# A change to a kernel

A Trainium2 kernel in Tile for eight cores. Each change is traced through the code before it is run; then its result is given, and at the end why.

## The inputs

From the reference program:

~~~python
D_MODEL = 2048
BATCH = 1
SEQ = 256
DEPTH = 1
H_A = 8
KV_A = 2
HPG_A = H_A // KV_A
HD_A = 128
L_CMP = 32
STRIDE_CMP = 16
L_SEL = 64
N_SEL = 8
WIN_A = 512
H_B = 8
KV_B = 2
HPG_B = H_B // KV_B
HD_B = 64
WIN_B = 128
H_C = 4
HD_C = 128
BLK_C = 256
TOPK_C = 3
Q_BLOCK = 128
GATHER_CHUNK = 64
N_GROUPS = 4
EXP_PER_GROUP = 8
N_EXPERTS = N_GROUPS * EXP_PER_GROUP
D_EXPERT = 256
TOPK_EXPERT = 2
LN_EPS = 1e-5
NEG_INF = -1e30
Q_A_W = H_A * HD_A
KV_A_W = 3 * 2 * KV_A * HD_A
GATE_A_W = 3 * H_A
Q_B_W = H_B * HD_B
KV_B_W = KV_B * HD_B
C_W = H_C * HD_C
MERGE_W = 3 * D_MODEL
IN_WIDTHS = (Q_A_W, KV_A_W, GATE_A_W, Q_B_W, KV_B_W, KV_B_W, C_W, C_W, C_W, MERGE_W)
D_IN = sum(IN_WIDTHS)
kernel_name = 'hybrid_nsa_swa_moba_hmoe'
~~~

The reference program's inputs, by name, type and shape, before any split over the cores:

~~~text
x: bfloat16 [1, 256, 2048]
w_in: bfloat16 [1, 2048, 11032]
nsa_cmp_pos: bfloat16 [1, 2, 32, 128]
nsa_cmp_w: bfloat16 [1, 2, 32, 128, 128]
sink_b: bfloat16 [1, 8]
w_br_a: bfloat16 [1, 1024, 2048]
w_br_b: bfloat16 [1, 512, 2048]
w_br_c: bfloat16 [1, 512, 2048]
w_out: bfloat16 [1, 2048, 2048]
ln1_g: bfloat16 [1, 2048]
ln1_b: bfloat16 [1, 2048]
w_group: bfloat16 [1, 2048, 4]
b_group: bfloat16 [1, 4]
w_router: bfloat16 [1, 2048, 32]
b_router: bfloat16 [1, 32]
w_gate: bfloat16 [1, 32, 2048, 256]
w_up: bfloat16 [1, 32, 2048, 256]
w_down: bfloat16 [1, 32, 256, 2048]
ln2_g: bfloat16 [1, 2048]
ln2_b: bfloat16 [1, 2048]
~~~

## The kernel

This version passes the check below. Parts that the changes do not touch are left out, as marked.

~~~python
import contextlib
import numpy as np
import ml_dtypes
from concourse import mybir
import concourse.bass as bass
BF = mybir.dt.bfloat16
F32 = mybir.dt.float32
ACT = mybir.ActivationFunctionType
ALU = mybir.AluOpType
AX = mybir.AxisListType
ds = bass.ds
CORES = ("core_a", "core_b", "hbm")
G8 = [list(range(8))]
ALPHA = 2.0 ** 0.25
EPS = 1e-5
NEG = -1e30
CAP = 64
WBUFS = 12
INF = 4
ENGS = [mybir.EngineType.PE, mybir.EngineType.Activation, mybir.EngineType.DVE, mybir.EngineType.Pool, mybir.EngineType.SP]
BIAS_W = 128 + 256 + 15 + 15 + 256 + 256
def input_shard_spec():
    return {
        "w_br_a": (None, None, CORES),
        "w_br_b": (None, None, CORES),
        "w_br_c": (None, None, CORES),
        "w_out": (None, CORES, None),
        "w_gate": (None, CORES, None, None),
        "w_up": (None, CORES, None, None),
        "w_down": (None, CORES, None, None),
    }
# ... lines 32 to 51 left out
def _const_table():
    i = np.arange(128)
    r, c = i[:, None], i[None, :]
    return np.concatenate(
        [np.eye(128), np.tile(np.repeat(np.arange(CAP), 4)[None, :], (128, 1)), (r < c % 32) & (r < 32), (r < 32) & (c >= 0), r == c // 32], 1
    ).astype(np.float32).astype(ml_dtypes.bfloat16)
def _f32_table():
    i = np.arange(128)
    same = (i[:, None] % 32 == i[None, :] % 32) / 2048.0
    return np.concatenate([np.eye(128), same], 1).astype(np.float32)
def _index_table():
    out = np.zeros((8, 16), np.int32)
    out[:, 0] = [1536, 1792, 2048, 2304, 1024, 1280, 768, 3096]
    out[:, 1] = [2584, 2968, 0, 384, 3352, 3736, 4120, 4504]
    out[:, 2] = [2 + 16, 2 + 16, 2 + 16, 3 + 16, 3 + 16, 3 + 16, 12, 13]
    for pid in range(8):
        for r in range(8):
            m3 = 3 if pid in (2, 3) else 0
            out[pid, 3 + r] = ((pid + r // 2) & (3 - m3)) + (m3 & (r % 3))
    return out
def _scale_table():
    out = np.ones((8, 128, 8), np.float32)
    a, b = 128.0 ** -0.5, 0.125
    for core, scales in {6: {0: a, 1: a}, 0: {2: b, 3: b, 4: b}, 1: {2: b}, 2: {2: a, 3: a, 4: a}, 3: {2: a, 3: a, 4: a},
                         4: {2: a, 3: a, 4: a}, 5: {2: a}}.items():
        for j, v in scales.items():
            out[core, :, j] = v
    out[:, :, 5] = np.arange(128) >= 31
    return out
def kernel(tc, ins, outs):
    nc = tc.nc
    SYNC = mybir.DependencyInfo(mybir.DependencyClass.Sync, mybir.DependencyReason.DATA)
# ... lines 84 to 88 left out
    with contextlib.ExitStack() as es:
        wp = es.enter_context(tc.sbuf_pool(name="wp", bufs=WBUFS))
        one = es.enter_context(tc.sbuf_pool(name="one", bufs=1))
        psp = es.enter_context(tc.psum_pool(name="psp", bufs=8))
        def bank(name, shape, dt=F32):
            return psp.tile(shape, dt, name=name, tag="bank")
        def wtile(name, shape):
            return wp.tile(shape, BF, name=name, tag="w")
        stream = []
        tiny = []
        def wload(out, in_, inflight=3):
            if tiny:
                tload(*tiny.pop(0))
            d = nc.sync.dma_start(out=out, in_=in_)
            if len(stream) >= inflight:
                tc.add_manual_dep(d.ins, stream[-inflight].ins.name, SYNC, reason="pace")
            stream.append(d)
            return d
        def sload(out, in_):
            nc.scalar.dma_start(out=out, in_=in_)
        def tload(out, in_):
            nc.sync.dma_start(out=out, in_=in_)
        xn = one.tile([128, 2, 2048], BF, name="xn", tag="N")
        xv = ins["x"][0].rearrange("(c p) d -> p c d", p=128)
        cb = one.tile([128, 512 + 4 * CAP], BF, name="cb")
# ... lines 114 to 119 left out
        sc = one.tile([128, 8], F32, name="sc")
        class Regs:
            def __init__(self, eng):
                self.pid = eng.partition_id()
                self.made = {}
            def __getattr__(self, k):
                if k not in self.made:
                    sa, pid = nc.s_assert_within, self.pid
                    self.made[k] = {
                        "grp": lambda: sa(pid >> 2, 0, 1),
                        "hlf": lambda: sa(pid >> 1, 0, 3),
                        "par": lambda: sa(pid & 1, 0, 1),
                        "six": lambda: sa((self.hlf + 1) >> 2, 0, 1),
                        "two": lambda: sa((self.hlf + 3) >> 2, 0, 1),
                        "mid": lambda: sa((self.hlf & 1) - self.six, 0, 1),
                        "third": lambda: sa((pid * 11) >> 5, 0, 2),
                    }[k]()
                return self.made[k]
        def late_sc():
            nc.scalar.dma_start(out=sc[:], in_=sc_d[ds(Regs(nc.scalar).pid, 1), :, :].rearrange("a p f -> p (a f)"))
        rok = sc[:, 5:6]
        def table(eng, pid_, col, lo, hi):
            return eng.value_load(tab_d[ds(pid_, 1), col:col + 1], min_val=lo, max_val=hi)
        rs = Regs(nc.sync)
        pid = rs.pid
        col_a = table(nc.sync, pid, 0, 0, 3096)
        col_b = table(nc.sync, pid, 1, 0, 4504)
        wv = ins["w_in"][0].rearrange("(k p) c -> p k c", p=128)
        wia = wtile("wia", [128, 16, 256])
        for q in range(4):
            wload(wia[:, 4 * q:4 * q + 4], wv[:, 4 * q:4 * q + 4, ds(col_a, 256)], 5)
        wib = []
        for q in range(2):
            t = wtile(f"wib{q}", [128, 8, 384])
            for hf in range(2):
                kk = 8 * q + 4 * hf
                wload(t[:, 4 * hf:4 * hf + 4], wv[:, kk:kk + 4, ds(col_b, 384)], INF)
            wib.append(t)
        cw = one.tile([128, 2, 4, 128], BF, name="cw", tag="s4")
        for kv in range(2):
            wload(cw[:, kv], ins["nsa_cmp_w"][0, kv].rearrange("l d e -> d l e")[:, ds(pid * 4, 4), :], INF)
        cp8 = one.tile([8, 128], BF, name="cp8")
        for kv in range(2):
            tload(cp8[kv * 4:kv * 4 + 4, :], ins["nsa_cmp_pos"][0, kv][ds(pid * 4, 4), :])
        def wquarter(t, v, n=16):
            for q in range(0, n, 4):
                wload(t[:, q:q + 4], v[:, q:q + 4], INF)
        wmg = []
        def load_mg(i):
            t = wtile(f"wmg{i}", [128, 16, 256])
            for q in range(0, 16, 4):
                wload(t[:, q:q + 4], wv[:, q:q + 4, ds(4888 + i * 2048 + pid * 256, 256)], INF)
            wmg.append(t)
        load_mg(0)
        bias = one.tile([128, BIAS_W], BF, name="bias", tag="s6")
        wload(bias[:], bias_d[ds(pid, 1), :, :].rearrange("a p f -> p (a f)"), INF)
        b_n0, b_n1 = bias[:, 0:128], bias[:, 128:384]
        b_c = [bias[:, 384:399], bias[:, 399:414]]
        b_b1, b_cc = bias[:, 414:670], bias[:, 670:926]
        wga = one.tile([128, 16, 24], BF, name="wga")
        wload(wga[:], wv[:, :, 2560:2584], INF)
        snk = one.tile([128, 8], BF, name="snk")
        tload(snk[:], ins["sink_b"][0:1, :].partition_broadcast(128))
        tload(cb[:, 128:], cb_d[:, 128:])
        xo = one.tile([128, 512], BF, name="xo")
        lnr = one.tile([4, 4, 512], BF, name="lnr", tag="s7")
        rb = one.tile([128, 36], BF, name="rb")
        for q in range(4):
            tiny.append((xo[32 * q:32 * q + 32, :], ins["x"][0][ds(pid * 32, 32), q * 512:(q + 1) * 512]))
        for i, nm in enumerate(("ln1_g", "ln1_b", "ln2_g", "ln2_b")):
            tiny.append((lnr[:, i], ins[nm][0].rearrange("(q f) -> q f", q=4)))
        tiny.append((rb[:, 0:4], ins["b_group"][0:1, :].partition_broadcast(128)))
        tiny.append((rb[:, 4:36], ins["b_router"][0:1, :].partition_broadcast(128)))
        load_mg(1)
        load_mg(2)
        wbab = wtile("wbab", [128, 16, 256])
        wba, wbb = wbab[:, 0:8], wbab[0:64, 8:16]
        wquarter(wba, ins["w_br_a"][0].rearrange("(k p) c -> p k c", p=128), 8)
        wload(wbb, ins["w_br_b"][0].rearrange("(k p) c -> p k c", p=64), INF)
        wbc = one.tile([128, 4, 256], BF, name="wbc")
        wload(wbc[:], ins["w_br_c"][0].rearrange("(k p) c -> p k c", p=128), INF)
        wo = wtile("wo", [128, 2, 2048])
        wov = ins["w_out"][0].rearrange("(k p) c -> p k c", p=128)
        for hf in range(4):
            wload(wo[:, hf // 2, hf % 2 * 1024:hf % 2 * 1024 + 1024], wov[:, hf // 2, hf % 2 * 1024:hf % 2 * 1024 + 1024], INF)
        cf = one.tile([128, 256], F32, name="cf")
        wload(cf[:], cf_d[:, :], INF)
        idf, blk = cf[:, 0:128], cf[:, 128:256]
        wrf = one.tile([128, 8, 2, 32], BF, name="wrf")
        wload(wrf[:], ins["w_router"][0].rearrange("(c p j) e -> p c j e", p=128, j=2), INF)
        wgf = one.tile([128, 8, 2, 4], BF, name="wgf")
        wload(wgf[:], ins["w_group"][0].rearrange("(c p j) e -> p c j e", p=128, j=2), INF)
        wg, wu, wd = [None] * 4, [None] * 4, [None] * 4
        for e in range(4):
# ... lines 214 to 219 left out
        for h in range(2):
            for e in range(4):
                v = ins["w_down"][0, e].rearrange("(k p) (q h c) -> p k q h c", p=128, q=4, h=2)
                for f in range(2):
                    wload(wd[e][:, f, :, h], v[:, f, :, h], INF)
        late_sc()
        es.enter_context(tc.manual_schedule(engines={mybir.EngineType.PE, mybir.EngineType.Activation,
                                                     mybir.EngineType.DVE, mybir.EngineType.Pool}))
        wrm = one.tile([128, 512], BF, name="wrm", tag="th0")
        nc.vector.memset(wrm[:], 0.0)
        def warm(n, after=None):
            pw_ = bank("pwarm", [128, 512])
            for _ in range(n):
                nc.tensor.matmul(pw_[:], lhsT=wrm[:, 0:128], rhs=wrm[:], start=True, stop=True)
# ... lines 234 to 238 left out
        xT = one.tile([128, 16, 256], BF, name="xT", tag="X")
        for c in range(2):
            for hb in range(2):
                pt = bank("pxt", [128, 8, 128], BF)
                for j in range(8):
                    k = hb * 8 + j
                    nc.tensor.transpose(pt[:, j, :], xn[:, c, k * 128:(k + 1) * 128], idb)
                dst = xT[:, hb * 8:hb * 8 + 8, c * 128:(c + 1) * 128]
                if hb == 0:
                    nc.vector.tensor_copy(dst, pt[:])
                else:
                    nc.scalar.copy(dst, pt[:])
        zs = one.tile([128, 6, 256], BF, name="zs", tag="s5")
        nc.gpsimd.memset(zs[:, 5:6], 0.0)
        zb = one.tile([128, 8, 256], BF, name="zb", tag="zb")
        om = one.tile([128, 640], BF, name="om")
        nc.gpsimd.memset(om[64:128, 384:640], 0.0)
        onef = one.tile([128, 128], F32, name="onef")
        nc.gpsimd.memset(onef[:], 1.0)
        mhalf = one.tile([128, 1], F32, name="mhalf")
        nc.gpsimd.memset(mhalf[:], -0.5)
        zr = one.tile([128, 24, 256], BF, name="zr", tag="Z")
        zra, zrb = zr[:, 0:16].rearrange("p (r a) t -> p r a t", a=2), zr[:, 16:24]
        cva = one.tile([128, 8, 62], F32, name="cva", tag="s8")
        tg = one.tile([128, 3, 2, 256], BF, name="tg")
        pgs = [None] * 3
        gate_work = [(i, m, q) for i in range(3) for m in range(2) for q in range(2)]
        def merge_gates(n):
            for _ in range(n):
                i, m, q = gate_work.pop(0)
                if q == 0:
                    pgs[i] = bank("pg", [128, 256])
                for k in range(8 * q, 8 * q + 8):
                    nc.tensor.matmul(pgs[i][:], lhsT=wmg[i][:, k, m * 128:(m + 1) * 128], rhs=xT[:, k, :],
                                     start=(k == 0), stop=(k == 15))
                if q == 1:
                    nc.scalar.activation(tg[:, i, m], pgs[i][:], ACT.Tanh, scale=0.5)
        def zdyn(b, t0=0, n=256):
            tt = slice(t0, t0 + n) if isinstance(t0, int) else ds(t0, n)
            return zr[:, ds(b, 1), tt].rearrange("p a t -> p (a t)")
        with tc.collective(replica_groups=G8, shared_outs=[zr[:], cva[:]], sems=3) as cc:
            pza = [bank(f"pza{j}", [128, 256]) for j in range(2)]
            for k, j in [(k, j) for k in range(12) for j in range(2)] + [(k, j) for j in range(2) for k in range(12, 16)]:
                nc.tensor.matmul(pza[j][:], lhsT=wia[:, k, j * 128:(j + 1) * 128], rhs=xT[:, k, :],
                                 start=(k == 0), stop=(k == 15))
            nc.scalar.mul(zs[:, 0], pza[0][:], sc[:, 0:1])
            nc.vector.tensor_scalar(zs[:, 1], pza[1][:], sc[:, 1:2], None, op0=ALU.mult)
            inc = cc.remote_dma_broadcast_einops(zra, zs[:, 0:2], remote_sem=cc.sems[0], repeat="R p a f -> S p R a f")
            rv, ra, rp = Regs(nc.vector), Regs(nc.scalar), Regs(nc.gpsimd)
            zbsel = []
# ... lines 289 to 292 left out
            for k, j in [(k, j) for k in range(12) for j in range(3)] + [(k, j) for j in range(3) for k in range(12, 16)]:
                nc.tensor.matmul(pzb[j][:, 0, :], lhsT=wib[k // 8][:, k % 8, j * 128:(j + 1) * 128],
                                 rhs=xT[:, k, :], start=(k == 0), stop=(k == 15))
            nc.vector.tensor_scalar(zs[:, 2], pzb[0][:, 0], sc[:, 2:3], None, op0=ALU.mult)
            nc.scalar.mul(zs[:, 3], pzb[1][:, 0], sc[:, 3:4])
            nc.vector.tensor_scalar(zs[:, 4], pzb[2][:, 0], sc[:, 4:5], None, op0=ALU.mult)
            for r in range(8):
                src = zs[:, ds(zbsel[r] + 2, 1), :].rearrange("p a t -> p (a t)")
                (zeng[r].copy if zeng[r] is nc.scalar else zeng[r].tensor_copy)(zb[:, r, :], src)
            inc2 = cc.remote_dma_broadcast_einops(zrb, zb[:], remote_sem=cc.sems[1], rearrange="R p S f -> S p R f")
            pcp = bank("pcp", [128, 8], BF)
            nc.tensor.transpose(pcp[:], cp8[:], idb[0:8, 0:8])
            cpT = one.tile([128, 8], BF, name="cpT")
            nc.scalar.copy(cpT[:], pcp[:])
            cc.wait_inc(cc.sems[0], inc, acquire=[zr[:, 0:16]])
            pcv = bank("pcv", [128, 2, 31])
            for kv in range(2):
                for lq in range(4):
                    nc.tensor.matmul(pcv[:, kv, 0:30], lhsT=cw[:, kv, lq, :],
                                     rhs=zr[:, 8 + 2 * kv:10 + 2 * kv, ds(rt.pid * 4 + lq, 15, step=16)],
                                     start=(lq == 0), stop=(lq == 3))
                for lq in range(4):
                    nc.tensor.matmul(pcv[:, kv, 30:31], lhsT=cw[:, kv, lq, :], rhs=cpT[:, kv * 4 + lq:kv * 4 + lq + 1],
                                     start=(lq == 0), stop=(lq == 3))
            cvs = one.tile([128, 62], F32, name="cvs")
            nc.vector.tensor_copy(cvs[:], pcv[:].rearrange("p a b -> p (a b)"))
            inc3 = cc.remote_dma_broadcast_einops(cva[:], cvs[:], remote_sem=cc.sems[2], repeat="R p f -> S p R f")
            vn = one.tile([128, 4, 2, 128], BF, name="vn", tag="s3")
            pvt = bank("pvt", [128, 3, 2, 128], BF)
            for i, b in ((0, rt.grp + 2), (1, rt.grp + 6)):
                for kk in range(2):
                    nc.tensor.transpose(pvt[:, i, kk, :], zdyn(b, kk * 128, 128), idb)
            nc.scalar.copy(vn[:, 0:2], pvt[:, 0:2])
            pvb = bank("pvb", [128, 2, 64])
            for kk in range(2):
                nc.tensor.matmul(pvb[:, kk, :], lhsT=zr[:, 15, kk * 128:(kk + 1) * 128], rhs=cb[:, ds(rt.grp * 64, 64)], start=True, stop=True)
            nc.scalar.copy(vn[:, 3, :, 0:64], pvb[:])
            pqb = bank("pqb", [64, 2, 256])
            nc.tensor.matmul(pqb[:, 1], lhsT=cb[:, ds(rt.grp * 64, 64)], rhs=zr[:, 14, :], start=True, stop=True)
            kbt = one.tile([64, 256], BF, name="kbt")
            nc.scalar.copy(kbt[:], pqb[:, 1])
            merge_gates(2)
            cc.wait_inc(cc.sems[2], inc3, acquire=[cva[:]])
            cc.wait_inc(cc.sems[1], inc2, acquire=[zr[:, 16:24]])
        nmx = one.tile([128, 9], F32, name="nmx")
        sm = one.tile([128, 9], F32, name="sm")
        rr = one.tile([128, 9], F32, name="rr")
        widths = [15, 128, 128, 15, 256, 256, 128, 256, 256]
        pb = [one.tile([128, w], BF, name=f"pb{u}") for u, w in enumerate(widths)]
        def pu(u):
            return pb[u][:]
        def logits(ps, b, q, k):
            nc.tensor.matmul(ps, lhsT=idb, rhs=b, start=True, stop=False)
            nc.tensor.matmul(ps, lhsT=q, rhs=k, start=False, stop=True)
        def softmax(u, src):
            nc.scalar.activation(pu(u), src, ACT.Exp, bias=nmx[:, u:u + 1], accum_out=sm[:, u:u + 1])
        def finish(us, gate=None, step=1):
            sl = slice(us[0], us[-1] + 1, step)
            nc.vector.reciprocal(rr[:, sl], sm[:, sl])
            if gate is not None:
                nc.vector.tensor_tensor(rr[:, sl], rr[:, sl], gate, op=ALU.mult)
            for u in us:
                nc.vector.tensor_scalar(pu(u), pu(u), rr[:, u:u + 1], None, op0=ALU.mult)
        def negmax(sl, src):
            nc.vector.tensor_reduce(nmx[:, sl], src, axis=AX.X, op=ALU.max, negate=True)
        pT = one.tile([128, 11, 128], BF, name="pT", tag="s2")
        tu = [(4, 0), (4, 1), (5, 0), (5, 1), (1, 0), (2, 0), (8, 0), (8, 1), (6, 0), (7, 0), (7, 1)]
        idx = {ub: n for n, ub in enumerate(tu)}
        def transposes(lo, hi, eng):
            pt = bank("ptr", [128, hi - lo, 128], BF)
            for n in range(lo, hi):
                u, kk = tu[n]
                nc.tensor.transpose(pt[:, n - lo, :], pu(u)[:, kk * 128:(kk + 1) * 128], idb)
            eng(pT[:, lo:hi], pt[:])
# ... lines 367 to 381 left out
        cvr = one.tile([128, 2, 31], F32, name="cvr")
        nc.vector.tensor_reduce(cvr[:].rearrange("p a b -> p (a b)"), cva[:].rearrange("p r f -> p f r"), axis=AX.X, op=ALU.add)
        kvcT = one.tile([128, 2, 15], BF, name="kvcT")
        for kv in range(2):
            nc.vector.tensor_scalar(kvcT[:, kv, :], cvr[:, kv, ds(rv.grp * 15, 15)], cvr[:, kv, 30:31], None, op0=ALU.add)
        skf = one.tile([128, 2], F32, name="skf")
        nc.vector.tensor_scalar(skf[:, 0:1], snk[:, ds(rv.pid, 1)], 1.0, None, op0=ALU.mult)
        nc.vector.tensor_scalar(skf[:, 1:2], skf[:, 0:1], -1.0, None, op0=ALU.mult)
        pvc = bank("pvc", [15, 128], BF)
        nc.tensor.transpose(pvc[:], kvcT[:, 1, :], idb)
        vcn = one.tile([15, 128], BF, name="vcn")
        nc.scalar.copy(vcn[:], pvc[:])
        s4 = bank("s4", [128, 2, 16])
        logits(s4[:, 0, 0:15], b_c[0], q0, kvcT[:, 0, :])
        logits(s4[:, 1, 0:15], b_c[1], q1, kvcT[:, 0, :])
        negmax(slice(0, 4, 3), s4[:, :, 0:15])
        softmax(0, s4[:, 0, 0:15])
        softmax(3, s4[:, 1, 0:15])
        qb = one.tile([64, 256], BF, name="qb")
        nc.vector.tensor_copy(qb[:], pqb[:, 0])
        s3 = bank("s3", [128, 256])
        logits(s3[:], b_cc, zdyn(rt.six + 20, nc.s_assert_within(rt.par * 128, 0, 128), 128), zdyn(rt.grp + 21))
        s2 = bank("s2", [128, 384])
        logits(s2[:, 0:128], b_n0, qb[:, 0:128], kbt[:, 0:128])
        logits(s2[:, 128:384], b_b1, qb[:, 128:256], kbt[:])
        pga = bank("pga", [128, 2, 24])
        for c in range(2):
            for k in range(16):
                nc.tensor.matmul(pga[:, c, :], lhsT=xT[:, k, c * 128:(c + 1) * 128], rhs=wga[:, k, :],
                                 start=(k == 0), stop=(k == 15))
        ga = one.tile([128, 2, 24], F32, name="ga")
        nc.scalar.activation(ga[:], pga[:], ACT.Tanh, scale=0.5)
        gs = one.tile([128, 2, 3], F32, name="gs")
        nc.vector.tensor_scalar(gs[:], ga[:, :, ds(rv.pid * 3, 3)], 0.5, 0.5, op0=ALU.mult, op1=ALU.add)
        nc.vector.tensor_tensor(gs[:, 0, 0:1], gs[:, 0, 0:1], rok, op=ALU.mult)
        finish((4, 5), gs[:, 1, 1:3])
        for kk in range(2):
            nc.tensor.transpose(pvt[:, 2, kk, :], zdyn(rt.two + 22, kk * 128, 128), idb)
        negmax(slice(8, 9), s3[:])
        softmax(8, s3[:])
        finish((1, 2), gs[:, 0, 1:3])
        finish((0, 3), gs[:, :, 0], 3)
        merge_gates(1)
        negmax(slice(6, 7), s2[:, 0:128])
        negmax(slice(7, 8), s2[:, 128:384])
        nc.vector.tensor_scalar(nmx[:, 6:8], nmx[:, 6:8], skf[:, 1:2], None, op0=ALU.min)
        softmax(6, s2[:, 0:128])
        softmax(7, s2[:, 128:384])
        transposes(0, 6, nc.vector.tensor_copy)
        pt3 = bank("pt3", [15, 2, 128], BF)
        nc.tensor.transpose(pt3[:, 0, :], pu(0), idb)
        nc.tensor.transpose(pt3[:, 1, :], pu(3), idb)
        pcT = one.tile([15, 2, 128], BF, name="pcT")
        nc.vector.tensor_copy(pcT[:], pt3[:])
        esk = one.tile([128, 2], F32, name="esk")
# ... lines 437 to 453 left out
        oall = one.tile([128, 8, 640], BF, name="oall", tag="R1")
        with tc.collective(replica_groups=G8, shared_outs=[oall[:]], sems=2) as cc:
            inc2 = cc.remote_dma_broadcast_einops(oall[:, :, 0:256], om[:, 0:256], remote_sem=cc.sems[1], repeat="R p f -> S p R f")
            poc = bank("poc", [128, 128])
            for kk in range(2):
# ... lines 459 to 464 left out
            nc.scalar.copy(om[0:64, 384:640], pob[:])
            inc = cc.remote_dma_broadcast_einops(oall[:, :, 256:640], om[:, 256:640], remote_sem=cc.sems[0], repeat="R p f -> S p R f")
            merge_gates(len(gate_work))
            lnq = one.tile([128, 4, 512], BF, name="lnq", tag="s8b")
# ... lines 469 to 478 left out
            gbf = one.tile([128, 2, 4, 4], F32, name="gbf")
            nc.vector.tensor_copy(gbf[:].rearrange("p i q a -> p i a q"), pgb[:, :, :, 0:128:32])
            gw = one.tile([128, 16, 36], F32, name="gw")
            cpr = one.tile([128, 2, 36], F32, name="cpr")
            bw = one.tile([128, 16, 36], F32, name="bw", tag="s2")
# ... lines 484 to 487 left out
            xres = one.tile([128, 2, 256], F32, name="xres", tag="s1")
            nc.vector.tensor_scalar(xres[:].rearrange("p h f -> p (h f)"), xo[:], ALPHA, None, op0=ALU.mult)
            cc.wait_inc(cc.sems[1], inc2, acquire=[oall[:, :, 0:256]])
            cc.wait_inc(cc.sems[0], inc, acquire=[oall[:, :, 256:640]])
        mg = one.tile([128, 2, 256], BF, name="mg")
        for m in range(2):
            cs = slice(m * 128, (m + 1) * 128)
            mu = one.tile([128, 3, 256], F32, name=f"mu{m}", tag=("mu", "zb")[m])
            for br in (0, 1, 2):
# ... lines 497 to 499 left out
                elif br == 1:
                    mm = [(wbb[:, h, cs], oall[0:64, h, 384:640]) for h in range(8)]
                else:
                    mm = [(wbc[:, j, cs], oall[:, 2 * j:2 * j + 2, 256:384]) for j in range(4)]
                for n, (l, r) in enumerate(mm):
# ... lines 505 to 509 left out
        def partial_half(nm, ysrc, h, lhs, rhs, early=False, add=False):
            pps_ = [bank(nm, [128, 2, 256]) for _ in range(4)]
            def mms(s2_, a, m):
                for q in range(4):
                    nc.tensor.matmul(pps_[s2_][32 * q:32 * q + 32, a], lhsT=lhs(m, 2 * s2_ + a), rhs=rhs(m, q, h),
                                     start=(m == 0), stop=(m == 1))
# ... lines 516 to 518 left out
            for s2_ in range(4):
# ... lines 520 to 527 left out
                elif s2_ % 2:
                    nc.scalar.copy(dst, pps_[s2_][:])
                else:
                    nc.vector.tensor_copy(dst, pps_[s2_][:])
        def send_half(cc, ysrc, ydst, h):
            return cc.remote_dma_broadcast_einops(ydst[:, h], ysrc[:, h], remote_sem=cc.sems[h], rearrange="R p S f -> S p R f")
        sq = one.tile([128, 256], F32, name="sq")
        def sum_half(nm, ydst, h):
            pys = bank(nm + "s", [128, 256])
            for r in range(8):
                nc.tensor.matmul(pys[:], lhsT=idb, rhs=ydst[:, h, r], start=(r == 0), stop=(r == 7))
            return pys
        def moment_half(pst, st, h):
            nc.tensor.matmul(pst[:], lhsT=blk, rhs=st[:, h], start=(h == 0), stop=(h == 1))
        def moments(nm, pst):
            nmean = one.tile([128, 1], F32, name=nm + "nmean")
            nc.vector.tensor_scalar(nmean[:], pst[:, 0:1], -1.0, None, op0=ALU.mult)
            var = one.tile([128, 1], F32, name=nm + "var")
            nc.vector.scalar_tensor_tensor(var[:], nmean[:], pst[:, 0:1], pst[:, 1:2], op0=ALU.mult, op1=ALU.add)
            nc.vector.tensor_scalar(var[:], var[:], 0.0, EPS, op0=ALU.max, op1=ALU.add)
            rstd = one.tile([128, 1], F32, name=nm + "rstd")
            nc.gpsimd.tensor_tensor(rstd[:], var[:], mhalf[:], op=ALU.pow)
            return nmean[:], rstd
        y1 = one.tile([128, 2, 8, 256], BF, name="y1", tag="N")
        ya1 = one.tile([128, 2, 8, 256], BF, name="ya1", tag="R2")
        with tc.collective(replica_groups=G8, shared_outs=[ya1[:]], sems=2) as cc:
            incs = []
            for h in range(2):
                partial_half("pw", y1, h, lambda m, s_: mg[:, m, 32 * s_:32 * s_ + 32],
                             lambda m, q, h: wo[:, m, q * 512 + h * 256:q * 512 + h * 256 + 256], h == 0)
                incs.append(send_half(cc, y1, ya1, h))
            for i, t in ((0, gw), (1, bw)):
                nc.vector.tensor_reduce(cpr[:, i], t[:].rearrange("p c e -> p e c"), axis=AX.X, op=ALU.add)
            pcs = bank("pcs", [128, 72])
            nc.tensor.matmul(pcs[:], lhsT=onef[:], rhs=cpr[:].rearrange("p a b -> p (a b)"), start=True, stop=True)
            csum = one.tile([128, 36], F32, name="csum")
            nc.vector.tensor_scalar(csum[:], pcs[:, 0:36], 1.0 / 2048, None, op0=ALU.mult)
            crow = one.tile([128, 36], F32, name="crow")
            nc.vector.tensor_tensor(crow[:], pcs[:, 36:72], rb[:], op=ALU.add)
            for h in range(2):
                cc.wait_inc(cc.sems[h], incs[h], acquire=[ya1[:, h]])
        z1 = one.tile([128, 2, 256], F32, name="z1", tag="s3")
        zg = one.tile([128, 2, 256], F32, name="zg", tag="s5")
        zT = one.tile([128, 2, 2, 128], F32, name="zT", tag="s2")
        st1 = one.tile([128, 2, 2], F32, name="st1")
        plg = bank("plg", [128, 36])
        def z_half(h, pys):
            nc.vector.scalar_tensor_tensor(z1[:, h], pys[:], 0.5, xres[:, h], op0=ALU.mult, op1=ALU.add,
                                           accum_out=st1[:, h, 0:1])
            nc.scalar.activation(sq[:], z1[:, h], ACT.Square, accum_out=st1[:, h, 1:2])
            nc.gpsimd.tensor_tensor(zg[:, h], z1[:, h], lnq[:, 0, h * 256:(h + 1) * 256], op=ALU.mult)
        def zt_half(h):
            pzt = bank("pzt", [128, 2, 128])
            zv = z1[:, h].rearrange("p (f j) -> p j f", j=2)
            for j in range(2):
                nc.tensor.transpose(pzt[:, j, :], zv[:, j], idf)
            nc.vector.tensor_copy(zT[:, h], pzt[:])
        def logit_half(h):
            for j in range(2):
                for q in range(4):
                    nc.tensor.matmul(plg[32 * q:32 * q + 32, :], lhsT=zT[:, h, j, 32 * q:32 * q + 32], rhs=gw[:, 4 * q + 2 * h + j, :],
                                     start=(h == 0 and j == 0), stop=(h == 1 and j == 1))
        z_half(0, sum_half("l1", ya1, 0))
        zt_half(0)
        pys = sum_half("l1", ya1, 1)
        logit_half(0)
        pst1 = bank("l1p", [128, 2])
        moment_half(pst1, st1, 0)
        z_half(1, pys)
        zt_half(1)
        moment_half(pst1, st1, 1)
        nmean, rstd = moments("l1", pst1)
        logit_half(1)
        slg = one.tile([128, 36], F32, name="slg")
# ... lines 602 to 604 left out
        def bc(ap, n):
            return ap.unsqueeze(len(ap.shape)).to_broadcast(list(ap.shape) + [n])
        def small(nm, w, dt=F32):
            return one.tile([128, w], dt, name=nm)
        x1b = one.tile([128, 2, 256], BF, name="x1b", tag="x1b")
        t1 = one.tile([128, 2, 256], F32, name="t1", tag="s4")
        xall = one.tile([128, 2, 8, 256], BF, name="xall", tag="R1")
        cwr = one.tile([128, 8, 32], BF, name="cwr")
        x1f = one.tile([128, 2, 256], F32, name="x1f", tag="s1")
        with tc.collective(replica_groups=G8, shared_outs=[xall[:], cwr[:]], sems=3) as cc:
            incs = []
            def centre(h, gain, zg_, t_, nm_):
                nc.vector.scalar_tensor_tensor(t_[:, h], gain[:, h * 256:h * 256 + 256], nm_, zg_[:, h], op0=ALU.mult, op1=ALU.add)
            for h in range(2):
                centre(h, lnq[:, 0], zg, t1, nmean)
            for h in range(2):
                nc.vector.scalar_tensor_tensor(x1b[:, h], t1[:, h], rstd[:], lnq[:, 1, h * 256:h * 256 + 256], op0=ALU.mult, op1=ALU.add)
                incs.append(cc.remote_dma_broadcast_einops(xall[:, h], x1b[:, h], remote_sem=cc.sems[h], repeat="R p f -> S p R f"))
            tl, lg = small("tl", 36), small("lg", 36)
            nc.vector.scalar_tensor_tensor(tl[:], csum[:], nmean, plt[:], op0=ALU.mult, op1=ALU.add)
# ... lines 625 to 648 left out
            nc.vector.tensor_tensor(cwm[:], c1[:], c2[:], op=ALU.max)
            inc3 = cc.remote_dma_broadcast_einops(cwr[:], cwm[:], remote_sem=cc.sems[2], repeat="R p f -> S p R f")
            for h in range(2):
                nc.vector.scalar_tensor_tensor(x1f[:, h], t1[:, h], rstd[:], lnq[:, 1, h * 256:h * 256 + 256], op0=ALU.mult, op1=ALU.add)
            for h in range(2):
                cc.wait_inc(cc.sems[h], incs[h], acquire=[xall[:, h]])
            cc.wait_inc(cc.sems[2], inc3, acquire=[cwr[:]])
        warm(18)
        cw4 = one.tile([128, 8, 4], BF, name="cw4")
        nc.vector.tensor_copy(cw4[:], cwr[:, :, ds(rv.pid * 4, 4)])
        sel = one.tile([128, 8, 4], BF, name="sel")
# ... lines 660 to 664 left out
        pos = one.tile([128, 8, 4], F32, name="pos")
        nc.vector.tensor_scalar(pos[:], sel[:], -4096.0, 4096.0, op0=ALU.mult, op1=ALU.add)
        posb = one.tile([128, 8, 4], BF, name="posb")
        nc.vector.tensor_tensor(posb[:], pos[:], pps[:], op=ALU.add)
        iot4 = iot.rearrange("p (c e) -> p c e", e=4)
        def slots(posb_):
            gt = one.tile([128, 8, CAP, 4], BF, name="gt", tag="s7")
            for hf in range(2):
                ss = slice(4 * hf, 4 * hf + 4)
                nc.vector.tensor_tensor(gt[:, ss], iot4.unsqueeze(1).to_broadcast([128, 4, CAP, 4]),
                                        posb_[:, ss].unsqueeze(2).to_broadcast([128, 4, CAP, 4]), op=ALU.is_equal)
            gwt = one.tile([32, 8, 4, CAP], BF, name="gwt", tag="zb")
            nc.gpsimd.tensor_tensor(gwt[:].rearrange("p s e c -> p s c e"), gt[0:32],
                                    cw4[0:32].unsqueeze(2).to_broadcast([32, 8, CAP, 4]), op=ALU.mult)
            return gt, gwt
        def gather(gt):
            xg = one.tile([128, 16, 4 * CAP], BF, name="xg", tag="X")
            for h in range(2):
# ... lines 683 to 688 left out
                for q in range(4):
                    dst = xg[:, 4 * q + 2 * h:4 * q + 2 * h + 2].rearrange("p k (e c) -> p k e c", e=4)
                    src = pxg[q][:].rearrange("p k (c e) -> p k e c", e=4)
                    if q % 2:
                        nc.scalar.copy(dst, src)
                    else:
                        nc.vector.tensor_copy(dst, src)
            return xg
# ... lines 697 to 700 left out
        most = one.tile([128, 1], F32, name="most")
        nc.vector.tensor_reduce(most[:], pct[:], axis=AX.X, op=ALU.max)
        mosti = one.tile([128, 1], mybir.dt.int32, name="mosti")
        nc.vector.tensor_copy(mosti[:], most[:])
        xg = gather(gt)
        yg = one.tile([128, 2, 2, 4, 256], BF, name="yg", tag="N")
        aT = one.tile([128, 2, 2, 2 * CAP], BF, name="aT")
        korder = [4 * q + 2 * h + j for h in range(2) for q in range(4) for j in range(2)]
        def gate_up(pr, mid=None):
            pgu = [bank(f"pgu{g}", [128, 256]) for g in range(2)]
            for n, k in enumerate(korder):
                if n == 11 and mid:
                    mid()
                for g, w in enumerate((wg, wu)):
                    for i in range(2):
                        e = 2 * pr + i
                        nc.tensor.matmul(pgu[g][CAP * i:CAP * i + CAP], lhsT=xg[:, k, e * CAP:(e + 1) * CAP], rhs=w[e][:, k],
                                         start=(n == 0), stop=(n == 15))
            th = one.tile([128, 256], F32, name=f"th{pr}", tag=f"th{pr}")
            nc.scalar.activation(th[:], pgu[0][:], ACT.Tanh, scale=0.5)
            sg = one.tile([128, 256], F32, name=f"sg{pr}", tag=f"sg{pr}")
            nc.vector.scalar_tensor_tensor(sg[:], th[:], 1.0, pgu[0][:], op0=ALU.add, op1=ALU.mult)
            a_ = one.tile([128, 256], BF, name=f"a{pr}")
            nc.vector.tensor_tensor(a_[:], sg[:], pgu[1][:], op=ALU.mult)
            return a_
        def act_t(pr, a_):
            pat = bank("pat", [128, 2, 128], BF)
            for f in range(2):
                nc.tensor.transpose(pat[:, f], a_[:, f * 128:f * 128 + 128], idb)
            nc.vector.tensor_copy(aT[:, pr], pat[:])
        def down(pr, h):
            dst = yg[:, pr, h]
            for q2 in range(2):
                pd = bank("pd", [128, 2, 256])
                for a in range(2):
                    for f in range(2):
                        for i in range(2):
                            e = 2 * pr + i
                            nc.tensor.matmul(pd[64 * i:64 * i + 64, a], lhsT=aT[:, pr, f, CAP * i:CAP * i + CAP], rhs=wd[e][:, f, 2 * q2 + a, h],
                                             start=(f == 0), stop=(f == 1))
                if q2 % 2:
                    nc.scalar.copy(dst[:, 2 * q2:2 * q2 + 2], pd[:])
                else:
                    nc.vector.tensor_copy(dst[:, 2 * q2:2 * q2 + 2], pd[:])
        def slots_t(gwt, tag=None):
            pgT = bank("pgT", [128, 2, 8, 32], BF)
            for pr in range(2):
                for s_ in range(8):
                    nc.tensor.transpose(pgT[:, pr, s_, :], gwt[:, s_, 2 * pr:2 * pr + 2, :].rearrange("p e s -> p (e s)"), idb[0:32, 0:32])
            gT = one.tile([128, 2, 8, 32], BF, name="gT", tag=tag or "gT")
            nc.scalar.copy(gT[:], pgT[:])
            return gT
        a0 = gate_up(0)
        a1 = gate_up(1, lambda: act_t(0, a0))
        gT = slots_t(gwt)
        y2 = one.tile([128, 2, 8, 256], BF, name="y2", tag="Z")
        ya2 = one.tile([128, 2, 8, 256], BF, name="ya2", tag="R2")
        def scatter(h):
            partial_half("pyc", y2, h, lambda pr, s_: gT[:, pr, s_, :], lambda pr, q, h: yg[:, pr, h, q])
        def overflow(hs):
            with tc.If(nmost > CAP):
                ov = one.tile([128, 4096], BF, name="ov", tag="X")
                yx = ov[0:CAP, 0:2048].rearrange("p (q c) -> p q c", q=4)
                gto = ov[:, 2048:2560].rearrange("p (s c) -> p s c", s=8)
                gwo = ov[0:32, 2560:3072].rearrange("p (s c) -> p s c", s=8)
                gTo = ov[0:CAP, 3072:3104]
                xgo = ov[:, 3328:3584].rearrange("p (q c) -> p q c", q=4)
                ao = ov[0:CAP, 3584:3840]
                aTo = ov[:, 3840:3968].rearrange("p (f c) -> p f c", f=2)
                npx = 4 * (256 // CAP - 1)
                posx = ov[:, 3968:3968 + 8 * npx].rearrange("p (s n) -> p s n", s=8)
                acc = one.tile([CAP, 2, 256], F32, name="acc", tag="s3")
                rgm = one.tile([128, 4], F32, name="rgm", tag="ga")
                nc.vector.tensor_reduce(rgm[:], idb.rearrange("p (q t) -> p q t", q=4), axis=AX.X, op=ALU.add)
                gtm = wtile("ovgt", [128, 8, 4, CAP])
                wgu = wtile("ovgu", [128, 2, 4, 256])
                wdo = wtile("ovd", [128, 2, 512])
                xc = one.tile([128, 8, 128], BF, name="xc", tag="zb")
                tho = one.tile([CAP, 2, 256], F32, name="tho", tag="s5")
                for p in range(256 // CAP - 1):
                    nc.vector.tensor_scalar(posx[:, :, 4 * p:4 * p + 4], posb[:], -float(CAP * (p + 1)), None, op0=ALU.add)
                with tc.For_i(0, npx) as n:
                    e = nc.s_assert_within(n & 3, 0, 3)
                    nc.vector.tensor_tensor(gto, iot4[:, :, 0].unsqueeze(1).to_broadcast([128, 8, CAP]),
                                            posx[:, :, ds(n, 1)].to_broadcast([128, 8, CAP]), op=ALU.is_equal)
                    for s_ in range(8):
                        nc.vector.tensor_tensor(gtm[:, s_], gto[:, s_].unsqueeze(1).to_broadcast([128, 4, CAP]),
                                                rgm[:].unsqueeze(2).to_broadcast([128, 4, CAP]), op=ALU.mult)
                    nc.vector.tensor_tensor(gwo, gto[0:32], cw4[0:32, :, ds(e, 1)].to_broadcast([32, 8, CAP]), op=ALU.mult)
                    nc.vector.memset(acc[:], 0.0)
                    with tc.For_i(0, 4) as hj:
                        hh, jj = nc.s_assert_within(hj >> 1, 0, 1), nc.s_assert_within(hj & 1, 0, 1)
                        nc.vector.tensor_copy(xc[:], xall[:, ds(hh, 1), :, ds(jj * 128, 128)].rearrange("p a s f -> p (a s) f"))
                        px = bank("px", [128, 4, CAP])
                        for s_ in range(8):
                            nc.tensor.matmul(px[:], lhsT=xc[:, s_], rhs=gtm[:, s_], start=(s_ == 0), stop=(s_ == 7))
                        nc.vector.tensor_copy(xgo, px[:])
                        for g, nm in enumerate(("w_gate", "w_up")):
                            src = ins[nm][0, ds(e, 1)].rearrange("a (q r) c -> r (a q) c", q=4)
                            nc.sync.dma_start(out=wgu[:, g], in_=src[ds(hj * 128, 128)])
                        pgu = bank("pgu", [CAP, 2, 256])
                        for q in range(4):
                            nc.tensor.matmul(pgu[:], lhsT=xgo[:, q], rhs=wgu[:, :, q], start=(q == 0), stop=(q == 3))
                        nc.vector.tensor_tensor(acc[:], acc[:], pgu[:], op=ALU.add)
                    nc.scalar.activation(tho[:, 0], acc[:, 0], ACT.Tanh, scale=0.5)
                    nc.vector.scalar_tensor_tensor(tho[:, 1], tho[:, 0], 1.0, acc[:, 0], op0=ALU.add, op1=ALU.mult)
                    nc.vector.tensor_tensor(ao, tho[:, 1], acc[:, 1], op=ALU.mult)
                    pao = bank("pao", [128, 2, CAP], BF)
                    for f in range(2):
                        nc.tensor.transpose(pao[:, f], ao[:, 128 * f:128 * f + 128], idb[0:CAP, 0:CAP])
                    nc.scalar.copy(aTo, pao[:])
                    for q in range(4):
                        pdo = bank("pdo", [CAP, 512])
                        src = ins["w_down"][0, ds(e, 1)].rearrange("a (f r) c -> r (a f) c", f=2)
                        nc.sync.dma_start(out=wdo[:], in_=src[:, :, q * 512:q * 512 + 512])
                        for f in range(2):
                            nc.tensor.matmul(pdo[:], lhsT=aTo[:, f], rhs=wdo[:, f], start=(f == 0), stop=(f == 1))
                        nc.scalar.copy(yx[:, q], pdo[:])
                    with tc.For_i(0, 8) as s_:
                        pgo = bank("pgo", [CAP, 32], BF)
                        nc.tensor.transpose(pgo[:], gwo[:, ds(s_, 1)].rearrange("p a c -> p (a c)"), idb[0:32, 0:32])
                        nc.scalar.copy(gTo, pgo[:])
                        pso = bank("pso", [128, 2, 256])
                        for q in range(4):
                            nc.tensor.matmul(pso[32 * q:32 * q + 32], lhsT=gTo, rhs=yx[:, q], start=True, stop=True)
                        dst = y2[:, hs, ds(s_, 1)].rearrange("p h a f -> p h (a f)")
                        nc.vector.tensor_tensor(dst, dst, pso[:, hs], op=ALU.add)
        with tc.collective(replica_groups=G8, shared_outs=[ya2[:]], sems=2) as cc:
            down(0, 0)
            down(0, 1)
            act_t(1, a1)
            down(1, 0)
            scatter(0)
            nmost = nc.values_load(mosti[0:1, 0:1], engines=ENGS, min_val=0, max_val=256)
            overflow(slice(0, 1))
            inc = send_half(cc, y2, ya2, 0)
            down(1, 1)
            scatter(1)
            overflow(slice(1, 2))
            inc2 = send_half(cc, y2, ya2, 1)
            cc.wait_inc(cc.sems[0], inc, acquire=[ya2[:, 0]])
            cc.wait_inc(cc.sems[1], inc2, acquire=[ya2[:, 1]])
        z2 = one.tile([128, 2, 256], F32, name="z2", tag="s3")
        z2g = one.tile([128, 2, 256], F32, name="z2g", tag="s5")
        st2 = one.tile([128, 2, 2], F32, name="st2")
        for h in range(2):
            pys = sum_half("l2", ya2, h)
            nc.vector.scalar_tensor_tensor(z2[:, h], x1f[:, h], ALPHA, pys[:], op0=ALU.mult, op1=ALU.add, accum_out=st2[:, h, 0:1])
            nc.scalar.activation(sq[:], z2[:, h], ACT.Square, accum_out=st2[:, h, 1:2])
            nc.gpsimd.tensor_tensor(z2g[:, h], z2[:, h], lnq[:, 2, h * 256:(h + 1) * 256], op=ALU.mult)
            if h == 0:
                pst2 = bank("l2p", [128, 2])
            moment_half(pst2, st2, h)
        nmean2, rstd2 = moments("l2", pst2)
        ob = one.tile([128, 2, 256], BF, name="ob", tag="x1b")
        t2 = one.tile([128, 2, 256], F32, name="t2", tag="s4")
        oa = one.tile([128, 2, 8, 256], BF, name="oa", tag="R1")
        with tc.collective(replica_groups=G8, shared_outs=[oa[:]], sems=2) as cc:
            incs = []
            for h in range(2):
                centre(h, lnq[:, 2], z2g, t2, nmean2)
            for h in range(2):
                nc.vector.scalar_tensor_tensor(ob[:, h], t2[:, h], rstd2[:], lnq[:, 3, h * 256:h * 256 + 256], op0=ALU.mult, op1=ALU.add)
                incs.append(cc.remote_dma_broadcast_einops(oa[:, h], ob[:, h], remote_sem=cc.sems[h], repeat="R p f -> S p R f"))
            for h in range(2):
                cc.wait_inc(cc.sems[h], incs[h], acquire=[oa[:, h]])
        for h in range(2):
            for q in range(4):
                eng = nc.sync if q % 2 == 0 else nc.scalar
                c0 = q * 512 + h * 256
                eng.dma_start(out=outs[0][0][:, c0:c0 + 256].rearrange("(s t) f -> t s f", s=8), in_=oa[32 * q:32 * q + 32, h])
~~~

## The check

Each version is built for the chip and then run in the instruction-level simulator with its race detector on. The run must end, and the outputs must be finite and agree with the reference within bounds. A version can fail by a data race, a semaphore race, a deadlock, NaN or inf, wrong values, a read of memory that it has not written, or a refusal by the build. The simulator fills memory that was never written with NaN and refuses most reads of bytes that still belong to an earlier tile. Tile gives a tile its slot at its first write; tiles of one tag take their slots in the order in which the code first writes them, while other ready work may be reordered; a deadlock over slots is found when the kernel is built.

## Change 1, to the kernel above

~~~diff
--- before.py
+++ after.py
@@ -161,6 +161,8 @@
         cp8 = one.tile([8, 128], BF, name="cp8")
         for kv in range(2):
             tload(cp8[kv * 4:kv * 4 + 4, :], ins["nsa_cmp_pos"][0, kv][ds(pid * 4, 4), :])
+        wga = one.tile([128, 16, 24], BF, name="wga")
+        wload(wga[:], wv[:, :, 2560:2584], INF)
         def wquarter(t, v, n=16):
             for q in range(0, n, 4):
                 wload(t[:, q:q + 4], v[:, q:q + 4], INF)
@@ -176,8 +178,6 @@
         b_n0, b_n1 = bias[:, 0:128], bias[:, 128:384]
         b_c = [bias[:, 384:399], bias[:, 399:414]]
         b_b1, b_cc = bias[:, 414:670], bias[:, 670:926]
-        wga = one.tile([128, 16, 24], BF, name="wga")
-        wload(wga[:], wv[:, :, 2560:2584], INF)
         snk = one.tile([128, 8], BF, name="snk")
         tload(snk[:], ins["sink_b"][0:1, :].partition_broadcast(128))
         tload(cb[:, 128:], cb_d[:, 128:])
@@ -331,6 +331,11 @@
             nc.tensor.matmul(pqb[:, 1], lhsT=cb[:, ds(rt.grp * 64, 64)], rhs=zr[:, 14, :], start=True, stop=True)
             kbt = one.tile([64, 256], BF, name="kbt")
             nc.scalar.copy(kbt[:], pqb[:, 1])
+            pga = bank("pga", [128, 2, 24])
+            for c in range(2):
+                for k in range(16):
+                    nc.tensor.matmul(pga[:, c, :], lhsT=xT[:, k, c * 128:(c + 1) * 128], rhs=wga[:, k, :],
+                                     start=(k == 0), stop=(k == 15))
             merge_gates(2)
             cc.wait_inc(cc.sems[2], inc3, acquire=[cva[:]])
             cc.wait_inc(cc.sems[1], inc2, acquire=[zr[:, 16:24]])
@@ -404,11 +409,6 @@
         s2 = bank("s2", [128, 384])
         logits(s2[:, 0:128], b_n0, qb[:, 0:128], kbt[:, 0:128])
         logits(s2[:, 128:384], b_b1, qb[:, 128:256], kbt[:])
-        pga = bank("pga", [128, 2, 24])
-        for c in range(2):
-            for k in range(16):
-                nc.tensor.matmul(pga[:, c, :], lhsT=xT[:, k, c * 128:(c + 1) * 128], rhs=wga[:, k, :],
-                                 start=(k == 0), stop=(k == 15))
         ga = one.tile([128, 2, 24], F32, name="ga")
         nc.scalar.activation(ga[:], pga[:], ACT.Tanh, scale=0.5)
         gs = one.tile([128, 2, 3], F32, name="gs")
@@ -728,9 +728,11 @@
             for f in range(2):
                 nc.tensor.transpose(pat[:, f], a_[:, f * 128:f * 128 + 128], idb)
             nc.vector.tensor_copy(aT[:, pr], pat[:])
-        def down(pr, h):
+        def down(pr, h, mid=None):
             dst = yg[:, pr, h]
             for q2 in range(2):
+                if q2 and mid:
+                    mid()
                 pd = bank("pd", [128, 2, 256])
                 for a in range(2):
                     for f in range(2):
@@ -779,7 +781,7 @@
                 tho = one.tile([CAP, 2, 256], F32, name="tho", tag="s5")
                 for p in range(256 // CAP - 1):
                     nc.vector.tensor_scalar(posx[:, :, 4 * p:4 * p + 4], posb[:], -float(CAP * (p + 1)), None, op0=ALU.add)
-                with tc.For_i(0, npx) as n:
+                with tc.For_i(0, nc.s_assert_within(((nmost + (CAP - 1)) >> 6) * 4 - 4, 0, npx)) as n:
                     e = nc.s_assert_within(n & 3, 0, 3)
                     nc.vector.tensor_tensor(gto, iot4[:, :, 0].unsqueeze(1).to_broadcast([128, 8, CAP]),
                                             posx[:, :, ds(n, 1)].to_broadcast([128, 8, CAP]), op=ALU.is_equal)
@@ -827,8 +829,7 @@
                         nc.vector.tensor_tensor(dst, dst, pso[:, hs], op=ALU.add)
         with tc.collective(replica_groups=G8, shared_outs=[ya2[:]], sems=2) as cc:
             down(0, 0)
-            down(0, 1)
-            act_t(1, a1)
+            down(0, 1, lambda: act_t(1, a1))
             down(1, 0)
             scatter(0)
             nmost = nc.values_load(mosti[0:1, 0:1], engines=ENGS, min_val=0, max_val=256)
@@ -836,15 +837,16 @@
             inc = send_half(cc, y2, ya2, 0)
             down(1, 1)
             scatter(1)
+            cc.wait_inc(cc.sems[0], inc, acquire=[ya2[:, 0]])
+            pys0 = sum_half("l2", ya2, 0)
             overflow(slice(1, 2))
             inc2 = send_half(cc, y2, ya2, 1)
-            cc.wait_inc(cc.sems[0], inc, acquire=[ya2[:, 0]])
             cc.wait_inc(cc.sems[1], inc2, acquire=[ya2[:, 1]])
         z2 = one.tile([128, 2, 256], F32, name="z2", tag="s3")
         z2g = one.tile([128, 2, 256], F32, name="z2g", tag="s5")
         st2 = one.tile([128, 2, 2], F32, name="st2")
         for h in range(2):
-            pys = sum_half("l2", ya2, h)
+            pys = pys0 if h == 0 else sum_half("l2", ya2, 1)
             nc.vector.scalar_tensor_tensor(z2[:, h], x1f[:, h], ALPHA, pys[:], op0=ALU.mult, op1=ALU.add, accum_out=st2[:, h, 0:1])
             nc.scalar.activation(sq[:], z2[:, h], ACT.Square, accum_out=st2[:, h, 1:2])
             nc.gpsimd.tensor_tensor(z2g[:, h], z2[:, h], lnq[:, 2, h * 256:(h + 1) * 256], op=ALU.mult)
~~~

### Trace

1. The diff, hunk by hunk.
 - `wga` tile and its `wload`: moved from after `bias` to after `cp8`. Touches pool `one`, tag `wga`, and the paced list `stream`.
 - `pga` and its 32 matmuls: moved from after `s2` into the first collective, before `merge_gates(2)`. Touches PSUM tag `bank`, `xT` and `wga`.
 - `down` gains `mid`, called at `q2 == 1`.
 - Outer `For_i` in `overflow`: end changes from `npx` (12) to an expression of `nmost`. Touches `posx` index `n`.
 - `act_t(1, a1)`: moved from after `down(0, 1)` into it. Touches `aT[:, 1]` and a bank.
 - `cc.wait_inc(cc.sems[0], ...)`: moved before the second `overflow`, followed by `pys0 = sum_half("l2", ya2, 0)`. Touches `sems[0]`, `ya2[:, 0]` and one bank.
 - The last loop takes `pys0` for `h == 0`.

2. The load of `wga`. `wload(wga[:], wv[:, :, 2560:2584], INF)` needs `wv`, defined before `wia`, and `tiny`, which is still empty there, so no extra `tload` is popped. It takes its place after the two `cw` loads. The stream then holds 4 (`wia`) + 4 (`wib`) + 2 (`cw`) = 10 entries, and the new one waits on `stream[-4]`, the third `wib` load. That target is earlier and needs nothing from the PE. `wga` has its own tag with one slot, so it waits for no release. The following `load_mg(0)` loads wait on older entries only. No cycle arises.

3. Who writes the operands of `pga` before it reads them? `xT` is filled by the four copies before the collective, and `wga` by the DMA of step 2. Tile orders the first matmul behind both. Shape: `lhsT` [128,128], `rhs` [128,24], output [128,24] at columns 0:24 and 24:48 of one bank. The second chain's `start` clears bits over the whole bank, but chain c=0 is already complete after its k=15. The Trainium skill's PSUM page says that only bits are cleared and data stays, so columns 0:24 survive.

4. Can the longer life of `pga` exhaust the eight banks? `pga` is now read only by `nc.scalar.activation(ga[:], pga[:], ...)` after `s2`. Walk the PE order: at `pga` the open banks are `pvt` (third part written later), `pqb` (column 0 used until `qb`), and perhaps `pcv` or `pvb`, whose copies stand earlier. Then `pg` comes from `merge_gates(2)`: units (0,0,0) and (0,0,1) close one bank, and its tanh is issued in the same call.
 Lines 367 to 381 are left out; the units 1, 2, 4 and 5 must be scored there, 128+128+256+256 = 768 fp32, so at least two banks. Next come `pvc`, `s4`, `s3` and `s2`. The copy of `pvc`, the readers of `s4` and the `qb` copy stand ahead of `s3`. At the first write of `s2` the printed banks whose last reader is still ahead are `pvt`, `pga` and `s3`, and `s2` makes four. Two for the unseen scores makes six, even if they were still open.

5. Would a strict ring of slots change step 4? From `pvt` the original order is `pvb, pqb, pg`, two or more score banks, `pvc, s4, s3`. Thus `s3` is already at least the eighth after `pvt`, while `pvt[:, 2]` is written after `s3`. A strict ring would have stopped the original, so slots come from a free pool, and the count in step 4 is the relevant one.

6. `down(0, 1, lambda: act_t(1, a1))`. First trip q2=0: `mid` is skipped, eight matmuls into `pd`, a vector copy. Second trip q2=1: `act_t` takes bank `pat`, two transposes of `a1`, and a vector copy into `aT[:, 1]`; then the second `pd` and a scalar copy. `down(0, 1)` reads `aT[:, 0]` only, and `a1` was written by `gate_up(1)`. The first reader of `aT[:, 1]` is `down(1, 0)`, later in order. The other callers leave `mid` as None. This one closes.

7. The dynamic trip count, by numbers. Inside `tc.If(nmost > CAP)`, `nmost` is 65 to 256. For 65: 128 >> 6 = 2, end 4, so n = 0..3, one extra pass. For 128: 191 >> 6 = 2, end 4; slots 64..127 are covered. For 129: 192 >> 6 = 3, end 8. For 256: 319 >> 6 = 4, end 12 = npx. For 64 or fewer the expression would be 0 or -4, but the body is not entered. Column n = 4p+e holds `posb - 64(p+1)` for expert e, so every occupied slot is served and the skipped columns would select no token.

8. Can `n` be legal as an index with a runtime end? `posx` has 12 columns and the end is bounded by `s_assert_within(..., 0, npx)`, so the largest n is 11. `nmost` was loaded with `engines=ENGS`, all five, so each engine of the loop holds it, the SP for the weight DMAs included. Shift, multiply, add and subtract on such values appear in `Regs`. How the builder derives the bound of `n` from a runtime end is not printed; nothing in the lines contradicts it.
 No collective stands in the loop, so unequal trip counts between cores leave no peer's signal unmatched.

9. The moved wait. Order per core: scatter(0), overflow(0:1), send half 0 on `sems[0]`, down(1,1), scatter(1), wait `sems[0]`, sum, overflow(1:2), send half 1 on `sems[1]`, wait `sems[1]`. Can cores block one another? The wait on `sems[0]` needs half 0 from every core, and each core issues that ahead of this wait and needs no half 1 for it. The wait on `sems[1]` needs each core to get past its `sems[0]` wait, already satisfiable. No cycle results. `sems[0]` receives only half-0 increments and `sems[1]` only half-1 increments, so no foreign increment can fill either count.

10. Reading `ya2` inside the collective. `sum_half` reads `ya2[:, 0]`, 8 × 256 bf16 = bytes 0..4095 per partition, after `acquire=[ya2[:, 0]]`. Peers may meanwhile land half 1 in bytes 4096..8191. The ranges are disjoint, and `shared_outs=[ya2[:]]` covers the whole tile from the start. Does local `y2` suffer? `overflow(slice(1, 2))` writes `y2[:, 1]` only, through `dst = y2[:, hs, ...]`, while send 0 reads `y2[:, 0]`. No race there.

11. `pys0` across the second `overflow`. It keeps one bank until the vector op on `z2[:, 0]`. The loops use `px`, `pgu`, `pao`, `pdo`, `pgo` and `pso`, six names whose readers follow them in the same body. With `pys0` that is seven banks even if all six were open at once. The scatter's four `pps_` banks are read by copies before; those lines are partly left out.
 `pys0` depends on nothing in the If, and its reader follows it, so the If waits on no later release.

12. The final loop. For h=0 it uses `pys0`, then allocates `pst2` and runs the first moment. For h=1 it sums `ya2[:, 1]` after its acquire. Tags `s3` and `s5` keep their order: `acc` and `tho` in both overflows, then `z2` and `z2g`. The values are those of the same eight-term sums.

13. Weighing. The riskiest new access is the read of `ya2[:, 0]` while half 1 is in flight; it is closed by `cc.wait_inc(cc.sems[0], inc, acquire=[ya2[:, 0]])` and the disjoint halves. The bank counts stay at or below eight, and the trip count covers every slot. The residue is the builder's treatment of a runtime loop end as the bound of `ds(n, 1)`. No printed line leads to a failure, so the forecast is a pass.

Verdict before the run: it passes the check (chance of passing: 79 in 100).

### Result

The version deadlocked.

~~~text
concourse.bass_interp.DeadlockException: Deadlock detected!
Tile px_2145 (needed by I-2044, BassTileConditionalBlock from kernel.py::763) is waiting for a slot of tag 'bank' of pool 'psp' (bufs=8); only 1 of that tag's slots is held (by l2s_2035), but this control-flow block can't start until as many are free as its body uses.
If the tiles on a line above must be live at the same time, raise bufs= for their tag or give some of them another tag.
Core 0, ins I-2211, InstRemoteDMABroadcastHostgenTriggerAnt from kernel.py::533 deadlocked waiting for instruction I-2210, InstTensorTensor from kernel.py::829 to complete in instruction I-2211
Core 0, ins I-2211, InstRemoteDMABroadcastHostgenTriggerAnt from kernel.py::533 deadlocked waiting for instruction I-2044, BassTileConditionalBlock from kernel.py::763 to start in instruction I-2211
Core 0, ins I-2212, InstRemoteWaitInc from kernel.py::844 deadlocked waiting for instruction I-2211, InstRemoteDMABroadcastHostgenTriggerAnt from kernel.py::533 to complete in instruction I-2212
Core 0, ins I-2216, InstTensorScalarPtr from kernel.py::850 deadlocked waiting for instruction I-2126, InstMemset from kernel.py::792 to start in instruction I-2216
Core 0, ins I-2216, InstTensorScalarPtr from kernel.py::850 deadlocked waiting for instruction I-2044, BassTileConditionalBlock from kernel.py::763 to start in instruction I-2216
Core 0, ins I-2217, InstActivation from kernel.py::851 deadlocked waiting for instruction I-2216, InstTensorScalarPtr from kernel.py::850 to complete in instruction I-2217
Core 0, ins I-2217, InstActivation from kernel.py::851 deadlocked waiting for instruction I-2044, BassTileConditionalBlock from kernel.py::763 to start in instruction I-2217
Core 0, ins I-2218, InstTensorTensor from kernel.py::852 deadlocked waiting for instruction I-2216, InstTensorScalarPtr from kernel.py::850 to complete in instruction I-2218
[cut]
~~~

## Trying a fix

Step 11 counts names instead of tiles. One body of the `If` asks for `px`, `pgu`, `pao`, four `pdo`, `pgo` and `pso`: nine tiles over eight slots. The message says that block I-2044, here `overflow(slice(1, 2))`, starts only with as many free as its body uses. `l2s` holds one, seven are free, and so the body evidently needs all eight.

The moved `pys0 = sum_half("l2", ya2, 0)` set it off: its only reader is I-2216, the `z2[:, 0]` operation behind the block. That reader cannot move ahead, since `z2` shares tag `s3` with `acc`, whose memset is I-2126. One repair is to empty the bank before the block into memory that lives across it. `sq` is float32, has the same shape, its own tag and no pending reader, and costs no space.

~~~diff
--- before.py
+++ after.py
@@ -840,4 +840,5 @@
             cc.wait_inc(cc.sems[0], inc, acquire=[ya2[:, 0]])
             pys0 = sum_half("l2", ya2, 0)
+            nc.vector.tensor_copy(sq[:], pys0[:])
             overflow(slice(1, 2))
             inc2 = send_half(cc, y2, ya2, 1)
@@ -847,5 +848,5 @@
         st2 = one.tile([128, 2, 2], F32, name="st2")
         for h in range(2):
-            pys = pys0 if h == 0 else sum_half("l2", ya2, 1)
+            pys = sq if h == 0 else sum_half("l2", ya2, 1)
             nc.vector.scalar_tensor_tensor(z2[:, h], x1f[:, h], ALPHA, pys[:], op0=ALU.mult, op1=ALU.add, accum_out=st2[:, h, 0:1])
             nc.scalar.activation(sq[:], z2[:, h], ACT.Square, accum_out=st2[:, h, 1:2])
~~~

The copy is the last reader of `l2s` and stands before the block, so all eight banks can be free at its start. The float32 sum is unchanged. The block writes nothing in `sq`, and the Square that overwrites it follows the `z2[:, 0]` operation that reads it. No space is added. What remains is a fault the deadlock hid: the runtime loop end, or the early read of `ya2[:, 0]`. Both look sound in the printed lines. Chance of passing: 86 in 100.

The patched version passed the check.

The run confirms that emptying `l2s` before the block cures the deadlock, with every part of change 1 kept; the patched version was not run on a chip. It costs one more Vector copy, which waits for half 0 from all cores, so the second block now waits for that too. The result does not say whether `nmost` exceeded `CAP`, so the runtime loop end is not proven. No other printed bank is held across an `overflow`.

## Why change 1 failed

The rule comes from the message: a control-flow block can start only when as many slots are free as its body uses. The body is a Tile `If`, scheduled as one unit, and a bank whose only reader stands behind it stays held while the block waits. If that reader in turn depends on the block, nothing can move. Before the change both sums stood after both overflows, so no sum held a bank there.

On a chip. The build stops while the instructions are being ordered, so no program exists and nothing reaches a chip.

The trace in hindsight. Step 11 failed twice. It counted "six names whose readers follow them in the same body" and reached seven banks, taking a name for one tile. With `pys0` the true total of tiles is ten.

It then closed with "its reader follows it, so the If waits on no later release". That is the wrong way round: a reader that cannot run before the block means that the bank is still held when the block asks for its slots. Step 12 noted the order of `acc` and `z2` on tag `s3`, yet did not see that this binds the reader behind the block. The messages also list a wait of I-2216 on the start of I-2044 itself, so a tag of its own for `z2` might not have freed the reader. Step 13's "bank counts stay at or below eight" and "No printed line leads to a failure" fall with step 11. The residue it named, the runtime loop end, was not the fault, since the patched version keeps that loop end.

Step 9 treats `cc.wait_inc` as something a core must get past. It holds no engine; later users of `ya2[:, 0]` wait. Its finding of no cycle between cores still stands.

To carry over. When a PSUM tile is made live across a Tile `If`, count every `tile()` call in the body, each trip of an unrolled Python loop separately. The body can reuse slots, since nine tiles pass over eight, so take no more than `bufs` as its need. Then add the tiles held from outside, and check whether the outside tile's reader can run before the block, shared tags included.
